# A change to a kernel

A Trainium2 kernel in raw Bass. Each change is traced through the code before it is run; then its result is given, and at the end why.

## The inputs

From the reference program:

~~~python
D_MODEL = 1024
BATCH = 1
SEQ = 256
DEPTH = 2
N_META = 16
EPS = 1e-6
SSD_D_INNER = 2 * D_MODEL
SSD_HEAD_DIM = 64
SSD_HEADS = SSD_D_INNER // SSD_HEAD_DIM
SSD_GROUPS = 8
SSD_HPG = SSD_HEADS // SSD_GROUPS
SSD_STATE = 128
SSD_CONV = 4
SSD_CHUNK = 128
SSD_CONV_DIM = SSD_D_INNER + 2 * SSD_GROUPS * SSD_STATE
SSD_IN_DIM = SSD_D_INNER + SSD_CONV_DIM + SSD_HEADS
MLA_HEADS = 16
MLA_NOPE = 64
MLA_ROPE = 32
MLA_V = 64
MLA_QK = MLA_NOPE + MLA_ROPE
MLA_Q_RANK = 384
MLA_KV_RANK = 256
MLA_IN_DIM = MLA_Q_RANK + MLA_KV_RANK + MLA_ROPE
ROPE_THETA = 10000.0
ATTN_BLOCK = 128
D_FF = 4 * D_MODEL
N_SSD_LAYERS = (DEPTH + 1) // 2
N_MLA_LAYERS = DEPTH // 2
N_MEM = 256
RMS_EPS = 1e-6
N_SUBNORMS = 6
ML_HEADS = 4
ML_QK_DIM = D_MODEL // 2 // ML_HEADS
ML_V_DIM = D_MODEL // ML_HEADS
ML_CHUNK = 64
ML_GATE_CAP = 15.0
ML_IN_WIDTH = 2 * ML_HEADS * ML_QK_DIM + 2 * D_MODEL + 2 * ML_HEADS
SB_HEADS = 16
SB_HEAD_DIM = D_MODEL // SB_HEADS
SB_BLOCK = 128
XA_HEADS = 4
def setup_inputs(seed=0):
    out = dict(first_inputs(seed))
    for name, value in second_inputs(seed + 1).items():
        if name != "x":
            out[name + "_2"] = value
    return out
def setup_inputs(seed=0):
    import zlib
    import numpy as np
    out = dict(_drawn_inputs(seed))
    spreads = {}
    factors = {'ssd_norm': 2.672,
     'mla_q_a_norm': 8.0,
     'mla_kv_a_norm': 8.0,
     'mla_q_norm': 8.0,
     'mla_k_norm': 8.0,
     'mem_norm_gain_2': 28.159,
     'ml_head_gain_2': 51.136,
     'norm_gains_2': 4.818}
    for name, (base, spread) in spreads.items():
        noise = np.random.default_rng([zlib.crc32(name.encode()), seed]).standard_normal(out[name].shape)
        drawn = base * np.exp(spread * noise) if base else spread * noise
        out[name] = __import__('jax').numpy.asarray(drawn.astype(out[name].dtype))
    for name, factor in factors.items():
        out[name] = (out[name] * factor).astype(out[name].dtype)
    return out
~~~

## The kernel

This version passes the check below. Parts that the changes do not touch are left out, as marked.

~~~python
from contextlib import ExitStack
import concourse.bass as bass
from concourse import mybir
ALU = mybir.AluOpType
ACT = mybir.ActivationFunctionType
AX = mybir.AxisListType
F32 = mybir.dt.float32
F32R = mybir.dt.float32r
T1 = 272
T2 = 256
NMETA = 16
TILES = [(0, 16), (16, 128), (144, 128)]
# ... lines 13 to 18 left out
for _n, _w in [("eps", 1), ("one", 1), ("lnmix", 16), ("ones", 128), ("ident", 128), ("tri", 128), ("convw", 128),
# ... lines 20 to 29 left out
KC = {
    "dt": 8, "ssd": 8, "ssdo": 8, "up0": 8, "down0": 8, "up1": 8, "down1": 8,
    "mlain": 8, "wqb": 3, "wk": 2, "wv": 8, "mlao": 8,
    "gate": 8, "mlin": 8, "mlo": 8, "sbqkv": 8, "sbo": 8,
    "xq0": 8, "xkv0": 8, "xo0": 8, "xq1": 8, "xkv1": 8, "xo1": 8, "gu0": 8, "gu1": 8,
# ... lines 35 to 40 left out
def make_plan():
# ... lines 42 to 61 left out
    p += [("gate", 0, 0)] + [("mlin", 0, m) for m in range(24)]
    p += xkv[0][0:6] + out("mlo", xkv[0][6:14])
    p += [("xq0", 0, m) for m in range(8)] + xkv[0][14:16] + out("xo0", xkv[1][0:5])
    p += ffn(0) + xkv[1][5:10]
    p += [("sbqkv", 0, m) for m in range(24)] + xkv[1][10:14] + out("sbo", xkv[1][14:16])
    p += [("xq1", 0, m) for m in range(8)] + out("xo1", [])
    p += ffn(1)
    return p
PLAN = make_plan()
AT = {b: i for i, b in enumerate(PLAN)}
MEMBANK = {("xkv0", 8): 3, ("xkv0", 9): 4, ("xkv0", 10): 5, ("xkv0", 11): 6, ("xkv0", 12): 3, ("xkv0", 13): 4,
         ("xkv1", 8): 3, ("xkv1", 9): 4, ("xkv1", 14): 3, ("xkv1", 15): 4}
NORMS = {"mix0": ("lnmix", 0, 0, T1), "mlp0": ("lnmlp", 0, 0, T1), "mla": ("lnmix", 1, 0, T1),
# ... lines 75 to 81 stand in the diff
    def __call__(self, *event):
        self.n += 1
        if isinstance(event[0], tuple) and len(event) == 1:
            event = event[0]
        assert self.count.setdefault(event, self.n) == self.n, event
        return self.sem, 1
    def __getitem__(self, event):
        event = event if isinstance(event, tuple) else (event,)
        return self.sem, self.count.get(event, 0)
class Nothing:
    def then_inc(self, sem, n):
        return self
class Queue:
    def __init__(self, eng):
        self.eng, self.seen, self.i, self.fed, self.tab, self.root = eng, {}, 0, 0, "", None
    def wait_ge(self, sem, n):
        if self.eng is None:
            return
        assert n >= 1, sem.name
        if self.seen.get(sem.name, 0) < n:
# ... lines 102 to 112 left out
    def activation(self, o, i, f, scale=1.0, bias=0.0, accum=None):
        if self.eng is None:
            return Nothing()
        if accum is None:
# ... lines 117 to 125 left out
    def ts(self, o, a, s1, op0, s2=None, op1=None):
        if self.eng is None:
            return Nothing()
        if op1 is None:
            return self.eng.tensor_scalar(o, a, s1, None, op0)
        return self.eng.tensor_scalar(o, a, s1, s2, op0, op1)
    def stt(self, o, a, s, b, op0, op1):
        if self.eng is None:
            return Nothing()
        return self.eng.scalar_tensor_tensor(out=o, in0=a, scalar=s, in1=b, op0=op0, op1=op1)
# ... lines 136 to 151 left out
def build_program(nc, cpack, xin, memin, W, out):
    with ExitStack() as ctx:
# ... lines 154 to 162 left out
        def cc(name, i=0, w=None, p0=0, p1=128):
            a, full = COLS[name]
            return cp[p0:p1, a + i:a + i + (full - i if w is None else w)]
# ... lines 166 to 179 left out
        banks = [ctx.enter_context(nc.psum_tensor(f"pb{i}", [128, 512], F32)) for i in range(8)]
        SUMS = banks[7]
        RST, RPO, RR2, RKV, RG0, RG1 = range(6)
        def row(n, T):
            return Rbuf[:, n, 0:T]
# ... lines 185 to 203 left out
        use = sig("block_done")
# ... lines 205 to 207 left out
        lnr, rough, nw, rms = sig("ln_of_sum"), sig("rms_rough"), sig("newton_step"), sig("rms_done")
        ah, al = sig("as_high"), sig("as_low")
        xpd, xpp = sig("x_added_dve"), sig("x_added_pool")
# ... lines 211 to 232 left out
        def bank_of(i):
# ... lines 234 to 236 left out
            return banks[3 if name == "mlao" and m == 3 else MEMBANK.get((name, m), i % 3)]
# ... lines 238 to 241 left out
        def pe_bank_free(q, i):
# ... lines 243 to 259 left out
            elif i > AT["mlin", 0, 23]:
                q.wait_ge(*evicted(max(j for j in range(i - 12, i) if bank_of(j) is bank_of(i))))
# ... lines 262 to 268 left out
        def pe_chunks(q, i, T, xs, k0, k1):
            o = bank_of(i)[:, 0:T]
            kc = KC[PLAN[i][0]]
            for k in range(k0, k1):
                xh, xl, ready = xs[k]
                wh = WH[:, i % NWS, k * 128:(k + 1) * 128]
                wl = WL[:, i % NWS, k * 128:(k + 1) * 128]
                q.wait_ge(*ready)
# ... lines 277 to 289 left out
        def hn_chunks(key):
            T = NORMS[key][3]
# ... lines 292 to 294 left out
        def pe_product(q, key, k, T, free):
            paired = key in PAIRED
            last = 4 if paired else 7
            if paired and k < 3:
                slot, ready = 2 * k, pair[key, k]
            else:
                slot = k + 3 if paired else k
                ready = square[key, slot]
            if k == 0 and free:
                q.wait_ge(*free)
            q.wait_ge(*ready)
            t = q.matmul(SUMS[:, 0:T], cc("ones"), SQ[:, slot, 0:T], k == 0, k == last)
            if k == last:
# ... lines 308 to 320 stand in the diff
                q.wait_ge(*square[key, c])
                q.tt(SQ[:, c - 1, 0:T], SQ[:, c - 1, 0:T], SQ[:, c, 0:T], ALU.add).then_inc(*pair(key, c // 2))
        def act_square(q, key, c, a, T, ready):
            q.wait_ge(*ready)
            q.activation(SQ[:, c, 0:T], a, ACT.Square).then_inc(*square(key, c))
        def act_table(q, key, r, T, D, free=None, eps=None):
            q.table(LOGS)
            q.wait_ge(*summed[key])
            if free:
                q.wait_ge(*free)
            q.activation(r, SUMS[0:r.shape[0], 0:T], ACT.Ln, 1.0 / D,
# ... lines 332 to 338 stand in the diff
                q.wait_ge(*rms[q.root])
            q.root = key
            q.stt(w, ss, eps * D, r, ALU.add, ALU.mult).then_inc(*nw(key, 0))
# ... lines 342 to 348 stand in the diff
            q.wait_ge(*ready)
            if free:
                q.wait_ge(*free)
            q.activation(HNH[:, c, 0:T] if d is None else d, x, ACT.Copy, cc(gname, gi * 8 + c, 1)).then_inc(*high(key, c))
            act_square(q, key, c, x, T, ready)
        def dve_norm(q, key, c, h=None, d=None):
            gname, gi, t0, T = NORMS[key]
            if h is None:
                h, d = HNH[:, c, 0:T], HNL[:, c, 0:T]
            q.wait_ge(*high[key, c])
            q.stt(d, X[:, c, t0:t0 + T], cc(gname, gi * 8 + c, 1), h.bitcast(F32), ALU.mult, ALU.subtract).then_inc(*hn(key, c))
        def act_part(q, tag, c, dst, src, free, *ready, scale=1.0):
            for w in ready:
# ... lines 362 to 433 left out
        def pe_prepare(q, g, i):
# ... lines 435 to 438 left out
            if p is None:
# ... lines 440 to 450 left out
            if p is not None:
# ... lines 452 to 457 left out
        def pe_apply(q, g, i):
# ... lines 459 to 462 left out
            if p is not None:
# ... lines 464 to 483 left out
        def pe_group_sums(q, key, s, T, free):
            q.wait_ge(*free)
            for c in range(2):
                q.wait_ge(*square[key, c])
                t = q.matmul(SUMS[:, 0:T], cc("ones"), SQ[:, 2 * s + c, 0:T], c == 0, c == 1)
            t.then_inc(*summed(key))
        def pe_ssd_core(q, g, k):
# ... lines 491 to 501 left out
            elif k == 11:
                pe_group_sums(q, ("ssd", g), g % 2, T1, rms["ssd", g - 1] if g else rms["mix0"])
        def pe_ssd(q):
# ... lines 505 to 534 left out
            for m in range(8):
# ... lines 536 to 539 left out
                pe_feed(q, "mlp0", m, T1, rms["ssd", 7])
# ... lines 541 to 573 left out
        def act_prepare(q, g, i):
# ... lines 575 to 590 left out
            if p is not None:
# ... lines 592 to 597 left out
        def act_ssd_core(q, g, k):
# ... lines 599 to 616 left out
            elif k == 11:
                act_table(q, key, row(RG0 + s, T1), T1, 256, vrow[g - 2, 1] if g > 1 else None)
# ... lines 619 to 636 left out
        def act_ssd(q):
# ... lines 638 to 642 left out
            act_table(q, "mix0", row(RST, T1), T1, 1024)
# ... lines 644 to 673 left out
            for m in range(8):
                i, b = act_block(q, "ssdo", 1, m, T1)
                act_norm(q, "mlp0", m, evd[i], use[AT["ssd", 0, 47]])
        def dve_dt(q, b):
            d = [dtT[0:32, k, :] for k in range(6)]
            q.wait_ge(*use[0])
            q.wait_ge(*rms["mix0"])
            q.tt(d[0], b[0:32, :], row(RST, T1)[0:32, :], ALU.mult).then_inc(*evd(0))
            q.wait_ge(*dta["1+e"])
            q.stt(d[4], d[3], -1.0, d[1], ALU.add, ALU.subtract).then_inc(*dtd("error"))
            q.wait_ge(*dta["ln"])
            q.tt(d[5], d[5], d[2], ALU.add).then_inc(*dtd("softplus"))
# ... lines 686 to 694 left out
        def dve_dt_core(q, k):
            b = banks[3]
            if k == 0:
                q.wait_ge(*dtd["adt"])
                for i, (o, L) in enumerate(TILES):
                    q.scan(dtT[0:32, 3, o:o + L], cc("ones", 0, L, 0, 32), dtT[0:32, 5, o:o + L], 0.0, ALU.mult,
                           ALU.add).then_inc(*acd("scanned", i))
# ... lines 702 to 710 left out
        def dve_prepare(q, g, i):
# ... lines 712 to 715 left out
            if p is not None:
# ... lines 717 to 719 left out
            if p is not None:
# ... lines 721 to 738 left out
        def dve_take(q, g, i):
            o, L, z = ssd_tile(g, i)
            G, y = G6[:, g % 3], YB[:, g % 2]
            if i == 1:
# ... lines 743 to 750 left out
                q.tt(STA[:, 1, :], STA[:, 1, :], banks[6][:, 0:256], ALU.add).then_inc(*sta1(g))
# ... lines 752 to 755 left out
            for c in range(2):
                t = q.stt(y[:, c, o:o + L], G[:, c, o:o + L], cc("ssdd", 2 * g + c, 1),
                          banks[5][:, 128 * c:128 * c + L], ALU.mult, ALU.add)
            t.then_inc(*ytake(g, i))
        def dve_ssd_core(q, g, k):
# ... lines 761 to 776 left out
            elif k == 8:
# ... lines 778 to 780 left out
                q.stt(y[:, :, :], y[:, :, :], 0.5, G6[:, g % 3, 4:6, :], ALU.mult, ALU.mult).then_inc(*gated(g))
            elif k == 12:
                dve_newton(q, key, row(RG0 + s, T1), SUMS[:, 0:T1], 256, rough[key])
            elif k == 13:
                q.wait_ge(*rms[key])
                if g:
                    q.wait_ge(*al["ssd", 2 * g - 1])
                for c in range(2):
                    q.tt(TMP[:, 6 + c, 0:T1], y[:, c, :], row(RG0 + s, T1), ALU.mult).then_inc(*vrow(g, c))
                for c in range(2):
                    q.wait_ge(*ah["ssd", 2 * g + c])
                    q.stt(ASL[:, 2 * g + c, 0:T1], TMP[:, 6 + c, 0:T1], cc("ssdn", 2 * g + c, 1),
                          ASH[:, 2 * g + c, 0:T1].bitcast(F32), ALU.mult, ALU.subtract).then_inc(*al("ssd", 2 * g + c))
        def dve_silu(q, n):
# ... lines 795 to 798 left out
            q.stt(G6[:, n // 6 % 3, n % 6, :], TMP[:, 3 + n % 2, 0:T1], 1.0, v, ALU.add, ALU.mult).then_inc(*silu(n))
        def dve_taps(q, n):
            if n % 6 < 4:
                q.wait_ge(*ident[n])
                for k in range(3):
# ... lines 804 to 806 left out
                    q.stt(v, ssd_source(n)[:, 0:T1 - 3 + k], cc("convw", 32 * k + ssd_channel(n), 1), v, ALU.mult,
                          ALU.add).then_inc(*tap(n, k))
        def dve_normed(q, c):
            q.wait_ge(*rms["mix0"])
            q.wait_ge(*summed["mix0"])
            q.tt(SQ[:, c, 0:T1], X[:, c, 0:T1], row(RST, T1), ALU.mult).then_inc(*xn(c))
        def dve_normed_low(q, c):
            q.wait_ge(*nh[c])
            q.stt(HNL[:, c, 0:T1], SQ[:, c, 0:T1], cc("lnmix", c, 1), HNH[:, c, 0:T1].bitcast(F32), ALU.mult,
                  ALU.subtract).then_inc(*nl(c))
        def dve_x(q, name, r, m, ready):
            i, b = dve_block(q, name, r, m, T1)
            q.wait_ge(*use[i])
            if ready:
                q.wait_ge(*ready)
            q.tt(X[:, m, 0:T1], X[:, m, 0:T1], b, ALU.add).then_inc(*evd(i))
        def dve_ssd(q):
# ... lines 824 to 826 left out
            dve_newton(q, "mix0", row(RST, T1), SUMS[:, 0:T1], 1024, rough["mix0"])
# ... lines 828 to 830 left out
            for n in range(48):
                i, b = dve_block(q, "ssd", 0, n, T1)
                if n < FIRST:
# ... lines 834 to 836 left out
                    q.tt(U[:, n % 2, :], b, row(RST, T1), ALU.mult).then_inc(*evd(i))
# ... lines 838 to 861 left out
            for m in range(8):
                dve_x(q, "ssdo", 1, m, evd[AT["ssdo", 0, m]])
                if m:
                    dve_norm(q, "mlp0", m - 1)
        def pool_ssd(q):
# ... lines 867 to 877 left out
            for m in range(8):
                pool_pair(q, "mlp0", m, T1)
# ... lines 880 to 889 left out
        def pe_mlp(q, l, nxt):
            key = f"mlp{l}"
            xs = hn_chunks(key)
            for kind, q4 in mlp_order():
                for m in range(8):
# ... lines 895 to 898 left out
                    else:
                        pe_block(q, f"down{l}", q4, m, MT[l], as_chunks(("up", l, q4), q4 % 2 * 8, 8, MT[l]))
                        if q4 == 3:
                            pe_feed(q, nxt, m, NORMS[nxt][3], rms[key])
        def act_mlp(q, l, nxt):
            key, T = f"mlp{l}", MT[l]
            for kind, q4 in mlp_order():
                if kind == "down" and q4 == 3:
                    q.table(LOGS)
                for m in range(8):
                    if kind == "up":
                        n, c = 8 * q4 + m, q4 % 2 * 8 + m
                        i, b = act_block(q, f"up{l}", 0, n, T)
                        if n == 0:
                            act_table(q, key, row(RST, T), T, 1024,
# ... lines 914 to 924 left out
        def dve_mlp(q, l, nxt):
            key, T = f"mlp{l}", MT[l]
            for kind, q4 in mlp_order():
                for m in range(8):
                    if kind == "up":
# ... lines 930 to 933 left out
                        if n == 0:
                            r = row(RST, T)
                            dve_newton(q, key, r, SUMS[:, 0:T], 1024, rough[key])
                            q.wait_ge(*rms[key])
                            if l:
                                q.wait_ge(*evd[AT["down0", 3, 7]])
                            q.tt(row(RR2, T), r, r, ALU.mult).then_inc(*r2(l))
                        dve_part(q, ("up", l, q4), m, ASL[:, c, 0:T], TMP[:, n % 4, 0:T], ASH[:, c, 0:T])
                    else:
# ... lines 943 to 948 left out
                        q.tt(TMP[:, 6 + n % 2, 0:T], b, row(RR2, T), ALU.mult).then_inc(*evd(i))
                        if q4 == 3 and m:
                            dve_norm(q, nxt, m - 1)
        def pool_mlp(q, l, nxt):
            T, t0 = MT[l], T1 - MT[l]
            for kind, q4 in mlp_order():
                for m in range(8):
# ... lines 956 to 960 left out
                    else:
# ... lines 962 to 967 left out
                        q.tt(X[:, m, t0:T1], X[:, m, t0:T1], TMP[:, 6 + n % 2, 0:T], ALU.add).then_inc(*xadd(l, q4, m))
                        if q4 == 3:
                            pool_pair(q, nxt, m, NORMS[nxt][3])
# ... lines 971 to 1013 left out
        def pe_kv_roots(q):
            q.wait_ge(*rms["mla"])
            for c in range(2):
                q.wait_ge(*square["kv", c])
                t = q.matmul(SUMS[:, 0:T1], cc("ones"), SQ[:, 3 + c, 0:T1], c == 0, c == 1)
# ... lines 1019 to 1026 left out
        def pe_q_roots(q):
            q.wait_ge(*rms["col", "kv"])
# ... lines 1029 to 1033 left out
        def pe_ksum(q, c):
# ... lines 1035 to 1037 left out
            t = q.matmul(SUMS[0:16, 0:T1], cc("sel2", 14 - 2 * c, 16), SQ[:, c % 3, 0:T1], c == 0, c == 7)
# ... lines 1039 to 1127 left out
        def pe_transposed(q, p):
# ... lines 1129 to 1132 left out
            else:
                q.wait_ge(*rkd["ss"])
# ... lines 1135 to 1169 left out
        def pe_mla(q):
            xs = hn_chunks("mla")
            for n, j in enumerate(LATENT):
                pe_block(q, "mlain", 0, j, T1, xs)
                if n == 0:
                    pe_rest(q, "mla", T1)
# ... lines 1176 to 1228 left out
            for m in range(4, 8):
                pe_block(q, "mlao", 0, m, T2, ox)
                pe_feed(q, "mlp1", m, T2, al["o", 7])
# ... lines 1232 to 1242 left out
        def act_columns(q, key, c0, n):
            q.wait_ge(*rcs[key])
            q.activation(RC[:, c0:c0 + n], banks[5][:, c0:c0 + n], ACT.Ln, 1.0, cc("eps")).then_inc(*lnr("col", key))
            q.wait_ge(*lnr["col", key])
            q.activation(RC[:, c0:c0 + n], RC[:, c0:c0 + n], ACT.Exp, -0.5).then_inc(*rough("col", key))
# ... lines 1248 to 1276 left out
        def act_root(q, p):
            r = RH[:, p % 2, :]
            q.wait_ge(*qss[p])
            q.activation(r[:, 4:8], r[:, 0:4], ACT.Ln, 1.0 / 96, cc("eps")).then_inc(*lnq(p))
# ... lines 1281 to 1284 left out
        def act_mla(q):
# ... lines 1286 to 1289 left out
            for n, j in enumerate(LATENT):
                act_block(q, "mlain", 0, j, T1)
                if n == 0:
                    act_table(q, "mla", row(RST, T1), T1, 1024, r2[0])
# ... lines 1294 to 1298 left out
                if n == 3:
                    act_table(q, "kv", row(RKV, T1), T1, 256)
# ... lines 1301 to 1313 left out
            q.wait_ge(*rkd["ss"])
            q.activation(RK[0:16, 0, :], RK[0:16, 1, :], ACT.Ln, 1.0 / 96, cc("eps", 0, 1, 0, 16)).then_inc(*lnr("rk"))
            q.wait_ge(*lnr["rk"])
            q.activation(RK[0:16, 0, :], RK[0:16, 0, :], ACT.Exp, -0.5).then_inc(*rough("rk"))
# ... lines 1318 to 1348 left out
            for m in range(8):
                i, b = act_block(q, "mlao", 0, m, T2)
                act_norm(q, "mlp1", m, evd[i], use[AT["mlain", 0, 2]])
        def dve_low_lat(q, j):
            q.wait_ge(*ah["lat", j])
            q.stt(ASL[:, j, 0:T1], ql[:, j, :], cc("qan", j, 1) if j < 3 else cc("kvan", j - 3, 1),
                  ASH[:, j, 0:T1].bitcast(F32), ALU.mult, ALU.subtract).then_inc(*al("lat", j))
            if j > 2:
                q.wait_ge(*ah["meta", j - 3])
                q.stt(LML[:, j - 3, :].rearrange("p (a b) -> p a b", b=16),
# ... lines 1359 to 1361 left out
        def dve_rope_keys(q, k):
            v = TMP[64:96, 0, 0:T1]
            w = TMP[64:128, 1, 0:T1]
            if k == 0:
                q.wait_ge(*rms["kv"])
                q.stt(w, SUMS[64:128, 0:T1], 256 * 1e-6, row(RKV, T1)[64:128, :], ALU.add, ALU.mult).then_inc(*kpe("inverse"))
# ... lines 1368 to 1373 left out
            elif k == 2:
                q.wait_ge(*kpe["cos"])
                q.wait_ge(*rcs["kv"])
                q.tt(kpr[64:96, 1, :], kpr[64:96, 0, :], v, ALU.add).then_inc(*kpe("turned"))
                q.wait_ge(*kpe["turned"])
                q.copy(kpr[96:128, 1, :], kpr[64:96, 1, :]).then_inc(*kpe("twice"))
            elif k == 3:
                q.wait_ge(*kpe["twice"])
                q.wait_ge(*kpe["inverse"])
                q.stt(kpr[64:128, 1, :], kpr[64:128, 1, :], 1.0 / 256, w, ALU.mult, ALU.mult).then_inc(*kpe("scaled"))
        def dve_columns(q, key, c0, n):
            dve_newton(q, ("col", key), RC[:, c0:c0 + n], banks[5][:, c0:c0 + n], 1, rough["col", key])
        def dve_value(q, v):
# ... lines 1387 to 1389 left out
            q.wait_ge(*rms["col", "kv"])
            if n == 0:
                q.stt(vmt[0:32, 4 * f:4 * f + 4, :], b[0:32, :].rearrange("p (a b) -> p a b", b=128), RC[0:32, 2:3],
# ... lines 1393 to 1395 left out
        def dve_query(q, p):
# ... lines 1397 to 1399 left out
            q.stt(Qt[:, p % 2, :].rearrange("p (e t) -> p e t", e=2),
                  banks[p % 2][:, :].rearrange("p (e t) -> p e t", e=2), cc("qn"), bc(cc("cs", NMETA, T2), 2),
                  ALU.mult, ALU.mult).then_inc(*qd(p))
        def dve_weigh_key(q, h):
            q.wait_ge(*kfill[h // 2])
            q.wait_ge(*bk[h])
            q.stt(Kt[:, h, :], Kt[:, h, :], cc("kn1"), banks[2][:, 0:T1], ALU.mult, ALU.mult).then_inc(*kw(h))
# ... lines 1407 to 1415 left out
        def dve_root_end(q, p):
            r = RH[:, p % 2, :]
            dve_newton(q, ("q", p), r[:, 4:8], r[:, 0:4], 96, rq[p])
            q.wait_ge(*rms["q", p])
            q.stt(r[:, 8:12].rearrange("p (e n) -> p e n", n=2), r[:, 4:8].rearrange("p (e n) -> p e n", n=2), SC,
# ... lines 1421 to 1439 left out
        def dve_mla(q):
            dve_norm(q, "mla", 7)
            R = row(RST, T1)
            for n, j in enumerate(LATENT):
                i, b = dve_block(q, "mlain", 0, j, T1)
                if n == 0:
                    dve_newton(q, "mla", R, SUMS[:, 0:T1], 1024, rough["mla"])
                    q.wait_ge(*rms["mla"])
                if n == 4:
                    dve_newton(q, "kv", row(RKV, T1), SUMS[:, 0:T1], 256, rough["kv"])
# ... lines 1450 to 1461 left out
            kv16 = row(RKV, T1)[0:16, :]
            for c in range(8):
# ... lines 1464 to 1466 left out
                if c == 5:
                    dve_columns(q, "q", 0, 2)
                    q.wait_ge(*rms["col", "q"])
# ... lines 1470 to 1476 left out
            q.tt(RK[0:16, 1, :], RK[0:16, 1, :], SUMS[0:16, 0:T1], ALU.mult).then_inc(*rkd("sums"))
            q.wait_ge(*rkd["sums"])
            q.tt(RK[0:16, 1, :], RK[0:16, 1, :], banks[5][0:16, 16:16 + T1], ALU.add).then_inc(*rkd("ss"))
            dve_block(q, "wv", 0, 0, 512)
            dve_query(q, 0)
            dve_newton(q, "rk", RK[0:16, 0, :], RK[0:16, 1, :], 96, rough["rk"])
            q.wait_ge(*rms["rk"])
# ... lines 1484 to 1519 left out
            for m in range(8):
# ... lines 1521 to 1523 left out
                q.tt(X[:, m, NMETA:T1], X[:, m, NMETA:T1], b, ALU.add).then_inc(*evd(i))
                if m == 0:
                    dve_split(q, i + 2)
                else:
                    dve_norm(q, "mlp1", m - 1)
        def pool_mla(q):
# ... lines 1530 to 1543 left out
            for m in range(8):
                pool_pair(q, "mlp1", m, T2)
# ... lines 1546 to 1551 left out
        yadd, ylast = sig("y_added"), sig("y_complete")
        ynorm = sig("y_normed_post")
        memsc = sig("mem_rooted")
        POSTS = ["mlo", "xo0", "fd0", "sbo", "xo1", "fd1"]
        NEXT = {"mlo": "xa0", "xo0": "ffn0", "fd0": "sb", "sbo": "xa1", "xo1": "ffn1", "fd1": None}
        GAIN = {"mlo": 1, "xo0": 3, "fd0": 5, "sbo": 7, "xo1": 9, "fd1": 11}
        HNFREE = {"xa0": ("mlin", 0, 23), "ffn0": ("xq0", 0, 7), "sb": ("gu0", 0, 43), "xa1": ("sbqkv", 0, 23),
                  "ffn1": ("xq1", 0, 7)}
        LAST = {"ml": ("down1", 3, 7), "xa0": ("mlin", 0, 23), "ffn0": ("xq0", 0, 7), "sb": ("fd0_5", 1, 7),
                "xa1": ("sbqkv", 0, 23), "ffn1": ("xq1", 0, 7)}
        FILL = {"mlo": [("k", 0, 6), ("k", 0, 7), ("v", 0, 0), ("v", 0, 1), ("v", 0, 2)],
                "xo0": [("k", 1, m) for m in range(5)],
                "fd0": [("k", 1, 5), ("k", 1, 6), ("k", 1, 7), ("v", 1, 0)],
# ... lines 1565 to 1572 stand in the diff
        def y_ready(post, m):
            if post[0:2] != "fd":
                return evd[AT[post, 0, m]]
            l = int(post[2])
            return yadd[l, 3, m] if m < 7 else ylast[l]
        def mem_tag(l):
            return f"mem{l}"
        def mem_parts(l, kind, m):
            if l == 0:
                return as_chunks("mem0", 8, 8, T2)
            if kind == "k" and m < 5:
                return as_chunks("mem0", 8, 8, T2)
            if kind == "k" or m == 0:
# ... lines 1586 to 1589 left out
        def pe_v_rows(q, ids, xs, j):
# ... lines 1591 to 1594 left out
            for t in range(2):
                o = bank_of(ids[t])[:, 0:256]
                for k in range(4):
                    xh, xl, ready = xs[4 * j + k]
                    wh = WH[:, ids[j] % NWS, 256 * k:256 * k + 256]
                    wl = WL[:, ids[j] % NWS, 256 * k:256 * k + 256]
                    q.wait_ge(*ready)
# ... lines 1602 to 1645 left out
        def pe_post(q, post, ax, free, begun=()):
# ... lines 1647 to 1654 left out
        def pe_post_norm(q, post):
            fill, nxt = FILL[post], NEXT[post]
# ... lines 1657 to 1661 left out
            if post == "xo1":
# ... lines 1663 to 1666 left out
            for m in range(8 if nxt else 0):
                pe_feed(q, nxt, m, T2, rms[post])
# ... lines 1669 to 1671 left out
        def pe_wave(q, post):
            nxt = NEXT[post]
# ... lines 1674 to 1678 left out
            for c in range(8):
                pe_product(q, nxt, c, T2, rms[post])
# ... lines 1681 to 1687 left out
        def act_post_norm(q, post):
            fill, nxt = FILL[post][FIRSTS[post]:], NEXT[post]
# ... lines 1690 to 1692 left out
            act_table(q, post, row(RPO, T2), T2, 1024, ynorm[POSTS[n - 1], 7] if n else None)
            for f in fill[:1]:
                act_fill_begin(q, *f)
            if post == "xo1":
                act_split(q, AT["xo1", 0, 7] + 1)
# ... lines 1698 to 1702 left out
                    for f in fill[m // 2 + 1:m // 2 + 2]:
                        act_fill_begin(q, *f)
        def dve_post(q, post):
            n = POSTS.index(post)
            for m in range(8):
                i, b = dve_block(q, post, 0, m, T2)
                if post == "xo1" and m == 7:
                    dve_split(q, i + 1)
                q.wait_ge(*use[i])
                if n:
                    q.wait_ge(*x_added(POSTS[n - 1], m))
                q.copy(Y[:, m, :], b).then_inc(*evd(i))
        def dve_post_norm(q, post):
# ... lines 1716 to 1725 stand in the diff
                    q.tt(d, d, Y[:, m, :], ALU.add).then_inc(*xpd(post, m))
                if nxt and m:
                    dve_norm(q, nxt, m - 1)
            q.wait_ge(*rms[post])
            for m in range(8):
                if m and m % 2 == 0:
                    for f in fill[m // 2:m // 2 + 1]:
                        dve_fill(q, *f)
                q.wait_ge(*y_ready(post, m))
                q.stt(Y[:, m, :], Y[:, m, :], cc("ng", gi * 8 + m, 1), r, ALU.mult, ALU.mult).then_inc(*ynorm(post, m))
                if m:
                    add(m - 1)
            add(7)
        def pool_post(q, post):
# ... lines 1740 to 1750 stand in the diff
        MEMPARTS = {"mem0": (8, lambda: use[AT["down1", 3, 7]]), "mem1": (8, lambda: use[AT["fd0_5", 1, 7]]),
                    "mem2": (0, lambda: use[AT["fd0_5", 0, 7]])}
        def act_mem(q, tag, c):
            c0, free = MEMPARTS[tag]
            act_part(q, tag, c, ASH[:, c0 + c, 0:T2], MR[:, c, :], free(), memsc[c])
        def dve_mem(q, tag, c):
            c0 = MEMPARTS[tag][0]
            dve_part(q, tag, c, ASL[:, c0 + c, 0:T2], MR[:, c, :], ASH[:, c0 + c, 0:T2])
        at[0] = base
        gt = carve(6, T2)
        KQ = carve(2, 2, T2)
        vtk2 = carve(2, 2, 256)
# ... lines 1763 to 1776 left out
        def pe_gate_core(q, k):
            if k == 1:
                q.wait_ge(*rms["ml"])
                for t in range(2):
                    mm = q.transpose(banks[4][:, 128 * t:128 * t + 128], row(RST, T2)[:, 128 * t:128 * t + 128], cc("ident"))
                mm.then_inc(*rtp("ml"))
# ... lines 1783 to 1786 left out
        def pe_ml_core(q, h, k):
            s = h % 2
            E = E3[:, s, :]
            if k == 0:
# ... lines 1791 to 1801 left out
                if not h:
                    q.wait_ge(*rtc["ml"])
# ... lines 1804 to 1821 left out
            elif k == 3:
                key = "ml", h
                q.wait_ge(*(rms["ml", h - 1] if h else rms["mem"]))
                for c in range(2):
                    q.wait_ge(*square[key, c])
                    q.matmul(SUMS[:, 0:T2], cc("ones"), SQ[:, 2 * s + c, 0:T2], c == 0, False)
                q.wait_ge(*dsq[h])
                q.matmul(SUMS[:, 0:T2], cc("ones"), SQ[:, 4 + s, 0:T2], False, True).then_inc(*summed(key))
        def pe_mlstm(q):
            xs = hn_chunks("ml")
            pe_block(q, "gate", 0, 0, T2, xs)
            pe_rest(q, "ml", T2)
            for n in range(24):
# ... lines 1835 to 1845 left out
                if n < 8:
                    pe_feed(q, "mem", n, T2, rms["ml"])
                if n == 8:
                    pe_rest(q, "mem", T2)
# ... lines 1850 to 1853 left out
            pe_post(q, "mlo", as_chunks("ml", 0, 8, T2, 2), rms["ml", 3])
            pe_post_norm(q, "mlo")
# ... lines 1856 to 1867 left out
        def act_ml_core(q, h, k):
# ... lines 1869 to 1876 left out
            elif k == 2:
# ... lines 1878 to 1882 left out
                for c in range(2):
                    q.activation(SQ[:, 2 * s + c, 0:T2], banks[5][:, 256 * c:256 * c + 256],
                                 ACT.Square).then_inc(*square(("ml", h), c))
            elif k == 3:
                act_table(q, ("ml", h), row(RG0 + s, T2), T2, 256, hg[h - 2] if h > 1 else None, 0.0)
            elif k == 5:
                act_part(q, "ml", h, ASH[:, 2 * h:2 * h + 2, 0:T2], HH[:, s], use[AT["down1", 2, 7]], hgo[h])
        def act_mlstm(q):
            act_block(q, "gate", 0, 0, T2)
            act_table(q, "ml", row(RST, T2), T2, 1024, r2[1])
            for n in range(24):
# ... lines 1894 to 1901 left out
                if j == 3:
# ... lines 1903 to 1905 left out
                    if h == 0:
                        q.wait_ge(*rtc["ml"])
# ... lines 1908 to 1912 left out
                if n == 8:
                    act_table(q, "mem", RM[:, :], T2, 1024)
                for x, k in ml_cores(n):
                    act_ml_core(q, x, k)
                if n < 8:
                    act_square(q, "mem", n, MR[:, n, :], T2, (s_mem, 16))
# ... lines 1919 to 1924 left out
            act_post(q, "mlo")
            act_post_norm(q, "mlo")
        def dve_gate_core(q, k):
            g = [gt[0:4, i, :] for i in range(6)]
            one = cc("onerow", 0, 256, 0, 4)
            if k == 0:
                q.wait_ge(*evd[AT["gate", 0, 0]])
                q.ts(gt[0:64, 0, :], gt[0:64, 0, :], cc("gatb", 0, 1, 0, 64), ALU.add).then_inc(*gd("biased"))
            elif k == 1:
                q.wait_ge(*rtp["ml"])
                q.copy(RT[:, :], banks[4][:, 0:256].rearrange("p (t c) -> p t c", t=2)[:, :, 0]).then_inc(*rtc("ml"))
# ... lines 1936 to 1939 left out
            elif k == 2:
                q.wait_ge(*ga["ln"])
                q.stt(g[1], g[1], 0.0, g[2], ALU.min, ALU.subtract).then_inc(*gd("log_f"))
                q.wait_ge(*gd["log_f"])
                q.scan(g[3], one, g[1], 0.0, ALU.mult, ALU.add).then_inc(*gd("b"))
# ... lines 1945 to 1949 left out
                q.tt(g[5], g[3], g[4], ALU.add).then_inc(*gd("bm"))
# ... lines 1951 to 1953 left out
        def dve_ml_core(q, h, k):
# ... lines 1955 to 1958 left out
            if k == 0:
# ... lines 1960 to 1968 left out
                q.stt(E, banks[4][:, 0:384], 128 ** -0.5, E, ALU.mult, ALU.mult).then_inc(*dm(h))
            elif k == 2:
# ... lines 1971 to 1974 left out
                q.stt(SQ[:, 4 + s, 0:T2], dn, 2e-6, dn, ALU.mult, ALU.mult).then_inc(*dsq(h))
            elif k == 4:
                r = row(RG0 + s, T2)
                dve_newton(q, ("ml", h), r, SUMS[:, 0:T2], 256, rough["ml", h], 0.0)
                q.wait_ge(*rms["ml", h])
                if h > 1:
                    q.wait_ge(*al["ml", h - 2])
                for c in range(2):
                    t = q.stt(H[:, c, :], banks[5][:, 256 * c:256 * c + 256], cc("hg", 2 * h + c, 1), r, ALU.mult, ALU.mult)
                t.then_inc(*hg(h))
            elif k == 5:
                q.wait_ge(*hgo[h])
                dve_part(q, "ml", h, ASL[:, 2 * h:2 * h + 2, 0:T2], H, ASH[:, 2 * h:2 * h + 2, 0:T2])
        def dve_mlstm(q):
            R = row(RST, T2)
            dve_norm(q, "ml", 7)
            i, b = dve_block(q, "gate", 0, 0, T2)
            dve_newton(q, "ml", R, SUMS[:, 0:T2], 1024, rough["ml"])
            q.wait_ge(*rms["ml"])
            q.wait_ge(*use[i])
            q.tt(gt[0:64, 0, :], b[0:64, :], R[0:64, :], ALU.mult).then_inc(*evd(i))
            for n in range(24):
# ... lines 1997 to 2005 left out
                elif j > 3:
                    if h:
                        q.wait_ge(*mtanh[h - 1, j])
                    q.stt(TMP[:, j % 2, 0:T2], b, 0.5, R, ALU.mult, ALU.mult).then_inc(*evd(i))
# ... lines 2010 to 2012 left out
                    q.ts(SO[:, s, j - 4, :], TMP[:, 2 + j % 2, 0:T2], 0.5, ALU.mult, 0.5, ALU.add).then_inc(*so(h, j))
                if n < 5:
                    dve_gate_core(q, n)
                if n == 8:
                    dve_newton(q, "mem", RM[:, :], SUMS[:, 0:T2], 1024, rough["mem"])
# ... lines 2018 to 2027 left out
            dve_post(q, "mlo")
            dve_post_norm(q, "mlo")
        def pool_mlstm(q):
# ... lines 2031 to 2041 left out
            for n in range(24):
                core(n)
                if n < 8:
                    pool_pair(q, "mem", n, T2)
            for m in range(6):
                core(24 + m)
            pool_post(q, "mlo")
            pool_post_norm(q, "mlo")
# ... lines 2050 to 2092 left out
        def pe_cross(q, l):
# ... lines 2094 to 2120 left out
            pe_post(q, f"xo{l}", ax, rms[key], begun)
            pe_post_norm(q, f"xo{l}")
        def act_xa_core(q, l, h, k):
# ... lines 2124 to 2137 left out
            else:
                act_part(q, f"xa{l}", h, ASH[:, 2 * h:2 * h + 2, 0:T2],
                         banks[6][:, :].rearrange("p (c q) -> p c q", c=2),
                         use[AT["mlo", 0, 7] if l == 0 else AT["sbo", 0, 7]], xov[l, h])
        def act_cross(q, l):
            key = f"xa{l}"
            q.table(LOGS)
            for m in range(8):
                act_block(q, f"xq{l}", 0, m, T2)
                if m == 0:
                    act_table(q, key, row(RST, T2), T2, 1024, evd[AT[LAST[key]]])
# ... lines 2149 to 2174 left out
        def dve_cross(q, l):
            key = f"xa{l}"
            R = row(RST, T2)
            dve_norm(q, key, 7)
            for m in range(8):
                i, b = dve_block(q, f"xq{l}", 0, m, T2)
                if m == 0:
                    if l:
                        dve_split(q, i + 1)
                    dve_newton(q, key, R, SUMS[:, 0:T2], 1024, rough[key])
                    q.wait_ge(*rms[key])
# ... lines 2186 to 2218 left out
        def pe_ffn(q, l):
            key, post = f"ffn{l}", f"fd{l}"
            xs = hn_chunks(key)
            for kind, q4 in ffn_order():
# ... lines 2223 to 2231 left out
                else:
                    for m in range(8):
                        pe_block(q, fd_name(l, q4), q4 % 2, m, T2, as_chunks(("gu", l, q4), q4 % 2 * 8, n, T2))
                        if q4 == 3:
                            pe_feed(q, post, m, T2, rms[key])
            pe_post_norm(q, post)
        def act_ffn(q, l):
            key, post = f"ffn{l}", f"fd{l}"
            for kind, q4 in ffn_order():
                c0, n = QUART[q4]
                if kind == "up":
                    for j in range(n):
                        x = c0 + j
                        i, b = act_block(q, f"gu{l}", 0, 2 * x, T2)
                        if x == 0:
                            act_table(q, key, row(RST, T2), T2, 1024, evd[AT[LAST[key]]])
# ... lines 2248 to 2267 left out
        def dve_ffn(q, l):
            key, post = f"ffn{l}", f"fd{l}"
            R = row(RST, T2)
            dve_norm(q, key, 7)
            if l:
                dve_split(q, AT["xo1", 0, 7] + 2)
            for kind, q4 in ffn_order():
                c0, n = QUART[q4]
                if kind == "up":
                    for j in range(n):
# ... lines 2278 to 2280 left out
                        if x == 0:
                            dve_newton(q, key, R, SUMS[:, 0:T2], 1024, rough[key])
                            q.wait_ge(*rms[key])
# ... lines 2284 to 2286 left out
                        q.stt(v, b, 0.5, R, ALU.mult, ALU.mult).then_inc(*evd(i))
# ... lines 2288 to 2290 left out
                        q.stt(v, TMP[:, 3 + x % 2, 0:T2], 1.0, v, ALU.add, ALU.mult).then_inc(*gsil(l, x))
# ... lines 2292 to 2297 left out
                else:
                    for m in range(8):
# ... lines 2300 to 2309 left out
                        if q4 == 3 and m == 7:
                            q.wait_ge(*evd[i])
                            q.wait_ge(*yadd[l, 2, 7])
                            q.tt(Y[:, 7, :], Y[:, 7, :], TMP[:, 6 + x % 2, 0:T2], ALU.add).then_inc(*ylast(l))
# ... lines 2314 to 2316 left out
        def pool_ffn(q, l):
            post = f"fd{l}"
            for q4 in (1, 2, 3):
                for m in range(8 if q4 < 3 else 7):
# ... lines 2321 to 2324 left out
                    q.tt(Y[:, m, :], Y[:, m, :], TMP[:, 6 + x % 2, 0:T2], ALU.add).then_inc(*yadd(l, q4, m))
                    if q4 == 3:
                        pool_pair(q, post, m, T2)
# ... lines 2328 to 2337 left out
        wex, sbo = sig("w_exp"), sig("sb_out_ps")
        def sb_cores(n):
            return [(c, n - 3 * c - 3) for c in range(8) if n - 3 * c - 3 in (0, 2, 3)]
        def pe_sb_core(q, c, k):
# ... lines 2342 to 2365 left out
            else:
# ... lines 2367 to 2369 left out
                for e in range(2):
# ... lines 2371 to 2374 left out
                    q.matmul(o[:, 128:256], vtk3[:, s, 1, 64 * e:64 * e + 64], w[:, 256:384], False, True,
                             True).then_inc(*sbo(c, e))
        def pe_sb(q):
# ... lines 2378 to 2389 left out
            pe_post(q, "sbo", as_chunks("sb", 0, 8, T2), rms["sb"])
            pe_post_norm(q, "sbo")
        def act_sb_core(q, c, k):
# ... lines 2393 to 2409 left out
            else:
                act_part(q, "sb", c, ASH[:, c, 0:T2], banks[6][:, 0:T2], use[AT["fd0_5", 0, 7]], sbo[c, 1])
# ... lines 2412 to 2428 left out
        def dve_sb_core(q, c, k):
            s = c % 2
            if k == 0:
                q.wait_ge(*vtt[c])
                if c > 1:
                    q.wait_ge(*sbo[c - 2, 1])
                q.copy(vtk3[:, s, :, :], banks[5][:, 0:256].rearrange("p (i d) -> p i d", i=2)).then_inc(*vtd(c))
                for e in range(2):
                    L = Ls[:, s, e, :]
                    q.wait_ge(*ll[c, e])
                    q.stt(L, banks[3 + e][:, 0:384], 0.0, L, ALU.max, ALU.add).then_inc(*lsp(c, e))
            elif k == 2:
                for e in range(2):
                    q.wait_ge(*zs[c, e])
                    if c > 1:
                        q.wait_ge(*sbo[c - 2, e])
                    q.tt(Ws[:, s, e, :], banks[3 + e][:, 0:384], cc("n384"), ALU.add).then_inc(*zd(c, e))
            else:
                dve_part(q, "sb", c, ASL[:, c, 0:T2], banks[6][:, 0:T2], ASH[:, c, 0:T2])
        def dve_sb(q):
            R = row(RST, T2)
            dve_norm(q, "sb", 7)
            for n in range(24):
# ... lines 2452 to 2454 left out
                if n == 0:
                    dve_newton(q, "sb", R, SUMS[:, 0:T2], 1024, rough["sb"])
                    q.wait_ge(*rms["sb"])
# ... lines 2458 to 2460 left out
                if j == 0:
                    q.stt(QK[:, s, 0, :], b, 0.125, R, ALU.mult, ALU.mult).then_inc(*evd(i))
# ... lines 2463 to 2487 left out
        def sync_program(q):
# ... lines 2489 to 2498 left out
            for c in range(8):
                q.wait_ge(*x_added("fd1", c))
# ... lines 2501 to 2570 left out
def kernel(**inputs):
# ... lines 2572 to 2606 left out
    ml = f["ml_w_in_2"][0]
# ... lines 2608 to 2703 left out
    mem = feat(f["mem_2"][0])
# ... lines 2705 to 2715 left out
~~~

## The check

Each version is built for the chip and then run in the instruction-level simulator with its race detector on. The run must end, and the outputs must be finite and agree with the reference within bounds. A version can fail by a data race, a semaphore race, a deadlock, NaN or inf, wrong values, a read of memory that it has not written, or a refusal by the build. The simulator fills memory that was never written with NaN and refuses most reads of bytes that still belong to an earlier tile.

## Change 1, to the kernel above

~~~diff
--- before.py
+++ after.py
@@ -75,7 +75,8 @@
          "mlp1": ("lnmlp", 1, NMETA, T2), "ml": ("ng", 0, NMETA, T2), "xa0": ("ng", 2, NMETA, T2),
          "ffn0": ("ng", 4, NMETA, T2), "sb": ("ng", 6, NMETA, T2), "xa1": ("ng", 8, NMETA, T2),
          "ffn1": ("ng", 10, NMETA, T2)}
-PAIRED = ("mlp0", "mla", "mlp1", "ml", "mem", "mlo", "xo0", "fd0", "sbo", "xo1", "fd1")
+PAIRED = ("mlp0", "mla", "mlp1", "ml", "mem", "mlo", "xo0", "fd0", "sbo", "xo1", "fd1", "xa0", "ffn0")
+AHEAD = ("xa0", "ffn0")
 class Sig:
     def __init__(self, sem):
         self.sem, self.n, self.count = sem, 0, {}
@@ -308,13 +309,13 @@
                 t.then_inc(*summed(key))
         def pe_feed(q, key, c, T, free):
             if key in PAIRED:
-                k = {4: 0, 6: 1, 7: 2}.get(c, -1)
+                ks = {7: [0, 1]}.get(c, []) if key in AHEAD else {6: [0], 7: [1, 2]}.get(c, [])
             else:
-                k = c - 3
-            if k >= 0:
+                ks = [c - 3] if c >= 3 else []
+            for k in ks:
                 pe_product(q, key, k, T, free)
         def pe_rest(q, key, T):
-            for k in range(3 if key in PAIRED else 5, 5 if key in PAIRED else 8):
+            for k in range(2 if key in AHEAD else 3 if key in PAIRED else 5, 5 if key in PAIRED else 8):
                 pe_product(q, key, k, T, None)
         def pool_pair(q, key, c, T):
             if c % 2 and c < 6:
@@ -332,7 +333,7 @@
                          cc("eps", 0, 1, 0, r.shape[0]) if eps is None else eps).then_inc(*lnr(key))
             q.wait_ge(*lnr[key])
             q.activation(r, r, ACT.Exp, -0.5).then_inc(*rough(key))
-        def dve_newton(q, key, r, ss, D, ready, eps=1e-6):
+        def dve_newton(q, key, r, ss, D, ready, eps=1e-6, to=None):
             w = TMP[0:r.shape[0], 5, 0:r.shape[1]]
             q.wait_ge(*ready)
             if q.root:
@@ -342,7 +343,7 @@
             q.wait_ge(*nw[key, 0])
             q.stt(w, w, -0.5 / D, r, ALU.mult, ALU.mult).then_inc(*nw(key, 1))
             q.wait_ge(*nw[key, 1])
-            q.stt(r, w, 1.5, r, ALU.add, ALU.mult).then_inc(*rms(key))
+            q.stt(r if to is None else to, w, 1.5, r, ALU.add, ALU.mult).then_inc(*rms(key))
         def act_norm(q, key, c, ready, free, d=None):
             gname, gi, t0, T = NORMS[key]
             x = X[:, c, t0:t0 + T]
@@ -1565,8 +1566,10 @@
                 "sbo": [("v", 1, 3)], "xo1": [], "fd1": []}
         WAVE = {"sbo": "xq1", "xo1": "gu1"}
         FIRSTS = {"mlo": 1, "xo0": 1, "fd0": 1, "sbo": 0, "xo1": 0, "fd1": 0}
+        def pool_adds(post):
+            return (1, 3, 5, 6) if post == "fd1" else (1, 3, 5, 7)
         def x_added(post, m):
-            return (xpp if m % 2 else xpd)[post, m]
+            return (xpp if m in pool_adds(post) else xpd)[post, m]
         def x_before(post, m):
             n = POSTS.index(post)
             return x_added(POSTS[n - 1], m) if n else xadd[1, 3, m]
@@ -1716,10 +1719,10 @@
             fill, nxt, gi = FILL[post][FIRSTS[post]:], NEXT[post], GAIN[post]
             for f in FILL[post][:FIRSTS[post]] + fill[:1]:
                 dve_fill(q, *f)
-            r = row(RPO, T2)
-            dve_newton(q, post, r, SUMS[:, 0:T2], 1024, rough[post])
+            r = SUMS[:, 256:256 + T2]
+            dve_newton(q, post, row(RPO, T2), SUMS[:, 0:T2], 1024, rough[post], to=r)
             def add(m):
-                if m % 2 == 0:
+                if m not in pool_adds(post):
                     d = X[:, m, NMETA:T1]
                     q.wait_ge(*ynorm[post, m])
                     q.wait_ge(*x_before(post, m))
@@ -1740,11 +1743,13 @@
             for m in range(8):
                 pool_pair(q, post, m, T2)
         def pool_post_norm(q, post):
-            for m in (1, 3, 5, 7):
+            for m in pool_adds(post):
                 d = X[:, m, NMETA:T1]
                 q.wait_ge(*ynorm[post, m])
                 q.wait_ge(*x_before(post, m))
                 q.tt(d, d, Y[:, m, :], ALU.add).then_inc(*xpp(post, m))
+                if NEXT[post] in AHEAD and m > 1:
+                    pool_pair(q, NEXT[post], m - 2, T2)
         def dve_mem_root(q, c):
             q.wait_ge(*rms["mem"])
             q.stt(MR[:, c, :], MR[:, c, :], cc("memn", c, 1), RM[:, :], ALU.mult, ALU.mult).then_inc(*memsc(c))
~~~

### Trace

1. Hunks in order.
 - `PAIRED` gains "xa0" and "ffn0", and `AHEAD` names the same two: SQ slots, the `pair` and `square` signals, bank 7.
 - `pe_feed` and `pe_rest`: which product k is issued at which feed index c.
 - `dve_newton`: new `to`, the destination of the last step.
 - `pool_adds(post)`: for fd1, chunk 6 goes to Pool and chunk 7 to DVE. `x_added` follows it.
 - `dve_post_norm`: `r = SUMS[:, 256:256 + T2]`, so the finished root lies in bank 7, columns 256 to 511. `row(RPO, T2)` stays as the rough value.
 - `pool_post_norm`: loops over `pool_adds` and issues `pool_pair(NEXT[post], m - 2)` for m = 3, 5, 7 when the next key is in AHEAD.

2. Product counts. For paired keys outside AHEAD, the feed gives k = 0 at c = 6 and k = 1, 2 at c = 7. The rest gives range(3, 5) = 3, 4. Together these are 0 to 4 once each, in order, with `last = 4`. For AHEAD, the feed gives 0, 1 at c = 7 and the rest gives 2, 3, 4. Slots are 2k for k < 3, so 0, 2, 4, then 6 and 7. For unpaired keys, c - 3 gives 0 to 4 and the rest gives 5 to 7. The feed for "mlp1" over m = 4 to 7 still meets c = 6 and 7. Every group starts with k = 0 and ends at its last product, so the counts agree.

3. Does every AHEAD pair get made? m runs 1, 3, 5, 7, and `m > 1` gives `pool_pair` with c = 1, 3, 5. The test `c % 2 and c < 6` holds for all three, which gives pairs 0, 1, 2. Product k = 2 waits `pair[key, 2]`, made after Pool's add of chunk 7. PE reaches it in `pe_rest`, and nothing on Pool before it waits for that PE work.

4. Can Pool lock up? At m = 3 Pool waits `square["xa0", 1]`. ACT makes it from chunk 1 once `xpp("mlo", 1)` has risen, which Pool issued two trips earlier. At m = 7 the pair needs square 5, which needs chunk 5, already added. ACT's chunk 2 needs DVE's add(2), which waits only ynorm 2 and an older add. The printed lines hold no cycle.

5. Is SQ reuse safe with Pool now a reader? Pool reads slots 1, 3, 5 and rewrites 0, 2, 4. PE waits `pair` before reading them, so `summed[key]` follows Pool's work as well. The next group's squares come after that group's root on the shown path.

6. fd1 split. Pool takes 1, 3, 5, 6; DVE takes 0, 2, 4, 7. `x_before("fd1", 7)` goes through `x_added("xo1", 7)`, which is `xpp` as produced. `x_before("fd1", 6)` is `xpd["xo1", 6]`, also as produced. The store waits `x_added("fd1", c)`, which picks the right signal for c = 6 and 7. No chunk is added twice or missed.

7. Operand legality of the moved root. The last Newton step reads w (TMP) and r (Rbuf), both SBUF, and writes fp32 to PSUM, which VectorE may do. The scaling `q.stt(Y[:, m, :], Y[:, m, :], cc(...), r, ...)` reads Y from SBUF and r from PSUM. That is one PSUM tensor, within the limit of the Trainium skill's PSUM page. 256 + 256 = 512 columns fills the bank exactly. DVE also waits `rms[post]` before the first read.

8. Are the bytes of r kept until ynorm 7? The next group writes `SUMS[:, 0:T]` with T = 256, so columns 0 to 255. Its first matmul clears written-bits across the bank but no data, and a DVE write does not depend on those bits. The values survive, so wrong numbers do not come from overwriting.

9. The bank itself remains. Which accesses to bank 7 now overlap? DVE reads it eight times, for m = 0 to 7, up to `ynorm(post, 7)`. PE's first product of the next norm waits `free = rms[post]` and its square or pair. `rms[post]` rises when the root is written, before all eight reads. Formerly that wait was enough, because DVE's last access to bank 7 was in the Newton steps.

10. Run fd0 to "sb", which is unpaired. `pe_feed(q, "sb", 3, T2, rms["fd0"])` issues k = 0, waiting `square["sb", 0]`. That follows ACT's chunk 0, which needs `xpd("fd0", 0)`. DVE issues add(0) directly after ynorm 1. So the chain behind the PE write contains only DVE reads m = 0 and 1. DVE reads m = 2 to 7 are ordered with it by nothing printed. k = 1 waits square 1, again well before ynorm 7. The sbo and xo1 waves call `pe_product(q, nxt, c, T2, rms[post])` for c = 0 to 7 with the same early wait.

11. Does the AHEAD delay close it for mlo and xo0? k = 0 at c = 7 waits `pair["xa0", 0]`, made after Pool's add 3, hence after ynorm 3. Reads 4 to 7 remain open. k = 1 waits pair 1, after ynorm 5; reads 6 and 7 remain. Being seventh in the PE program gives only issue position. Lines 1657 to 1661 and 1663 to 1666 are left out, but they would have to wait for ynorm 7 to close this, and none of the printed waits does.

12. Does having disjoint columns help? The PSUM page says that TensorE writing and VectorE reading one bank and quadrant at once is a collision even at different columns, and that the guard must go by bank. Both accesses span all 128 partitions, so every quadrant is shared. Each DVE pass over 256 elements lasts long enough for a 256-column matmul to fall inside it.

13. Weighing. Pairing, the fd1 split, operand rules and data survival hold. The moved root leaves PE writes to bank 7 unordered with DVE reads of it, first in the mlo norm and more widely at sbo, fd0 and xo1. The forecast is a PSUM bank conflict. The remaining doubt is whether the check judges by bank or only by bytes; by bytes alone the version would pass.

Verdict before the run: it fails with a data race (chance of passing: 36 in 100).

### Result

The version failed with a data race.

~~~text
PsumBankConflict: PSUM bank conflict (core 0): PE WRITE(pb7) and the earlier DVE READ(pb7) both use PSUM bank 7, partitions 0-31, and nothing orders them: the earlier instruction is DVE instruction #1183 and engine PE is only synchronized with DVE instructions through #1180.
Prior Instruction I-21474 : DVE TensorScalarPtr wait:S[evicted_dve]>=132 out=[dt.float32@SCR_set+1280:[[16128, 128], [1, 256]]] in=[dt.float32@SCR_set+1280:[[16128, 128], [1, 256]], dt.float32@cp_set+2913:[[3005, 128], [1, 1]], dt.float32@pb7_set+256:[[512, 128], [1, 256]]] op0=AluOpType.mult reverse0=False op1=AluOpType.mult reverse1=False apply_transpose=False is_tensor_scalar_addr=False is_scalar_tensor_tensor=True is_tensor_tensor_scan=False negate_second_output=False  update:S[y_normed_post]++1
Current Instruction I-9206 :  PE Matmult wait:S[pair_added]>=19 out=[dt.float32@pb7_set:[[512, 128], [1, 256]]] in=[dt.float32@SQ_set:[[2176, 128], [1, 256]], dt.float32@cp_set+18:[[3005, 128], [1, 128]]] start_tensor_calc=True stop_tensor_calc=False tile_size=(128, 128) tile_position=(0, 0) 
~~~

## Trying a fix

Steps 9 to 11 found this fault. PE's `Matmult`, waiting `pair_added` >= 19, writes bank 7. The prior DVE instruction #1183 still reads `pb7_set+256`, while PE knows DVE only through #1180. `r = SUMS[:, 256:256 + T2]` is the fault wherever another norm follows.

~~~diff
--- before.py
+++ after.py
@@ -1720,5 +1720,5 @@
             for f in FILL[post][:FIRSTS[post]] + fill[:1]:
                 dve_fill(q, *f)
-            r = SUMS[:, 256:256 + T2]
+            r = SUMS[:, 256:256 + T2] if nxt is None else row(RPO, T2)
             dve_newton(q, post, row(RPO, T2), SUMS[:, 0:T2], 1024, rough[post], to=r)
             def add(m):
~~~

For the five posts with a next norm, the root returns to SBUF, so DVE's last bank 7 access precedes `rms[post]`, which PE awaits. `fd1` keeps its PSUM root because no norm follows. Pairing, the later feed and the Pool split stay. The next use of `RPO` already waits `ynorm` 7, and no wait is added that could deadlock. The remaining risk is a hidden fault in the new SQ pairing or in an omitted line. Chance of passing: 86 in 100.

The patched version passed the check.

The run confirms that the race is gone and that the pairing, later feed and `fd1` split pass together, though none was tested alone; the patched version was not run on a chip. The patch cures the fault: for five posts the eight root reads leave bank 7, with no added wait. It gives up the PSUM root there, keeping it for `fd1` alone. That one line covers each affected norm, so no other printed place needs mending.

## Why change 1 failed

The deciding rule is in the Trainium skill's PSUM page: accesses by two engines must be ordered by bank and quadrant, even at disjoint columns. In the kernel before, `rms[post]` sufficed because the root lay in `row(RPO, T2)`, so the scaling reads never touched bank 7. A chip could be harmed too: where the two accesses overlap in time, that page gives `PSUM_COLLISION`, status 1004, and wrong reads.

The trace in hindsight. Step 9 decided it, with step 11 for the reported norm and step 12 for the bank rule. Step 4 is false in "issued two trips earlier": over (1, 3, 5, 7), m = 1 is one trip before m = 3. Step 11 is false in "seventh in the PE program": c = 7 of 0 to 7 is the eighth feed. Steps 5 and 11 leaned on left-out lines; the failing run shows that no hidden wait in PE's norm code orders the reported read. The doubt in step 13, bank or bytes, is settled: the checker goes by bank. The wider windows of step 10, at fd0, sbo and xo1, were not reported. The patched version has none of them: only the root of fd1 stays in bank 7, and no norm follows it.

To carry over. When a value that VectorE or ScalarE reads is moved into a PSUM bank that another engine also uses, check that the other engine's next access to that bank in the same quadrants is ordered after the last read. A wait for the value's own ready signal does not do that, and disjoint columns give no protection.
